# A change to a kernel

A Trainium2 kernel in raw Bass. Each change is traced through the code before it is run; then its result is given, and at the end why.

## The inputs

From the reference program:

~~~python
D_MODEL = 1024
BATCH = 1
SEQ = 256
DEPTH = 1
HEAD_DIM = 64
A_GROUPS = 4
A_WIDTH = A_GROUPS * HEAD_DIM
CHUNK = 128
B_HEADS = 6
B_WIDTH = B_HEADS * HEAD_DIM
DIL_PAIRS = ((128, 1), (512, 4), (2048, 16))
C_HEADS_PER_GROUP = 2
C_GROUPS = len(DIL_PAIRS)
C_HEADS = C_GROUPS * C_HEADS_PER_GROUP
C_WIDTH = C_HEADS * HEAD_DIM
C_DILATIONS = tuple(d for (w, d) in DIL_PAIRS for _ in range(C_HEADS_PER_GROUP))
N_OFFSETS = DIL_PAIRS[0][0] // DIL_PAIRS[0][1] + 1
MIX_WIDTH = A_WIDTH + B_WIDTH + C_WIDTH
IN_WIDTH = 2 * A_WIDTH + 3 * B_WIDTH + 3 * C_WIDTH
Q_BLOCK = 128
D_FF = 2816
CONV_WIDTH = 3
ROPE_THETA = 10000.0
EPS = 1e-6
N_MOD = 6
DEPTH_2 = 2
GRID_W = 64
N_HEADS = 16
N_KV_HEADS = 4
HEAD_DIM_2 = D_MODEL // N_HEADS
GROUP = N_HEADS // N_KV_HEADS
ATTN_QKV = N_HEADS * HEAD_DIM_2 + 2 * N_KV_HEADS * HEAD_DIM_2
GLA_HEADS = 4
GLA_DK = D_MODEL // 2 // GLA_HEADS
GLA_DV = D_MODEL // GLA_HEADS
GLA_QK = GLA_HEADS * GLA_DK
GLA_V = GLA_HEADS * GLA_DV
def setup_inputs(seed=0):
    out = dict(first_inputs(seed))
    for name, value in second_inputs(seed + 1).items():
        if name != "x":
            out[name + "_2"] = value
    return out
def setup_inputs(seed=0):
    import zlib
    import numpy as np
    out = dict(_drawn_inputs(seed))
    spreads = {}
    factors = {'g_sgu': 3.627,
     'conv_b': 2.971,
     'attn_q_norm_2': 8.0,
     'attn_k_norm_2': 6.744,
     'gla_b_gate_2': 3.091,
     'gla_out_norm_2': 3.114}
    for name, (base, spread) in spreads.items():
        noise = np.random.default_rng([zlib.crc32(name.encode()), seed]).standard_normal(out[name].shape)
        drawn = base * np.exp(spread * noise) if base else spread * noise
        out[name] = __import__('jax').numpy.asarray(drawn.astype(out[name].dtype))
    for name, factor in factors.items():
        out[name] = (out[name] * factor).astype(out[name].dtype)
    return out
~~~

## The kernel

This version passes the check below. Parts that the changes do not touch are left out, as marked.

~~~python
from contextlib import ExitStack
import numpy as np
import concourse.bass as bass
from concourse import mybir
ALU = mybir.AluOpType
ACT = mybir.ActivationFunctionType
AX = mybir.AxisListType
F32 = mybir.dt.float32
F32R = mybir.dt.float32r
P = 128
D = 1024
S = 256
KT = D // P
TT = S // P
HD = 64
EPS = 1e-6
D_FF = 2816
FF_STEPS = D_FF // S
MLP_STEPS = 4 * D // S
GLA_IN = 3104
CHUNK = KT * S
RAW_SLOTS = 4
SPLIT_SLOTS = 3
SP3 = 3 * P
# ... lines 25 to 42 stand in the diff
    {"conv_w0": 22 * 2, "conv_w1": 22 * 2},
    {"conv_w2": 22 * 2, "conv_b": 22 * 2},
]
COL_AT, N_COLS = {}, 0
for _rows in ROWS:
    for _name, _n in _rows.items():
        COL_AT[_name] = N_COLS
        N_COLS += _n
def constants():
# ... lines 52 to 78 left out
    out["after"], out["twice"] = np.tile(k > q, (1, TT)), np.tile(1.0 + (k == q), (1, TT))
# ... lines 80 to 82 left out
    out["inv_freq"] = inv[r % 32][:, None]
    out["eps"] = np.full((P, 1), EPS)
# ... lines 85 to 99 stand in the diff
    for layer in range(2):
# ... lines 101 to 108 left out
LOAD_OF = {key: n for n, key in enumerate(STREAM)}
# ... lines 110 to 146 stand in the diff
    for n in range(4):
        s += [("project", "wo", n)] + ([("squares", 4, n)] if n < 3 else [])
    for layer in range(2):
# ... lines 150 to 160 stand in the diff
                  ("head_norm", 2), ("head_norm", 3)]
            s += [("split", 7, k) for k in range(KT)]
# ... lines 163 to 180 left out
def build(nc, a, out, known):
    marks, banks, counts, sems = {}, {}, {}, {}
    ctx = ExitStack()
    with ctx:
        def sb(name, shape, dt=F32):
# ... lines 186 to 190 left out
        def mark(name, *event, by=1):
            counts[name] = counts.get(name, 0) + by
            assert (name, *event) not in marks, (name, event)
            marks[(name, *event)] = (name, counts[name])
            return sem(name), by
        def same(event, as_event):
            assert event not in marks, event
            marks[event] = marks[as_event]
        def at(*event):
            name, value = (event[0], 1) if known is None else known[0][event]
            return sem(name), value
# ... lines 202 to 204 left out
        const = sb("const", [P, CONST_COLS])
        rows = sb("rows", [P, len(ROWS), P])
        cols = sb("cols", [P, N_COLS])
        mod = sb("mod", [P, 48])
        gain = sb("gain", [P, 4, KT])
        c_act = sb("c_act", [P, KT])
        ada = sb("ada", [P, 2, D])
# ... lines 212 to 218 left out
        work = sb("work", [P, 8, S])
        arena = sb("arena", [P, 48 * S])
# ... lines 221 to 224 left out
        pos_i = sb("pos_i", [P, S], mybir.dt.int32)
# ... lines 226 to 230 left out
        def cst(name):
            o, w = CONST_AT[name]
            return const[:, o:o + w]
        def col(name, i=0, n=1):
            return cols[:, COL_AT[name] + i:COL_AT[name] + i + n]
# ... lines 236 to 243 left out
        def take(pe, *job):
            b = ring["set"][ring["n"] % len(ring["set"])]
            ring["n"] += 1
            if b in ring["last"]:
                pe.wait_ge(*evacuated(*ring["last"][b]))
            ring["last"][b] = job
            banks[job] = b
            return psum[b]
        def bank(*job):
            return psum[0 if known is None else known[1][job]]
        u_t, v_tok, v_nrm = area(0, 2), area(2, 2), area(4, 2)
        bqz, bk_t = area(6, 6), area(12, 3)
# ... lines 256 to 266 stand in the diff
            o = h * SP3 if h < 4 else 27 * S + (h - 4) * SP3
            return arena[:, o:o + SP3]
        ff_g, ff_v, ff_s = area(0, 2), area(2, 2), area(4, 2)
        aqz, ak_dup, v2 = area(6, 16), area(22, 4), area(26, 2)
        att_p = area(28, 6).rearrange("p (b q) s -> p b q s", b=3)
        att_pt = area(34, 4).rearrange("p (b q) s -> p b q s", b=2)
# ... lines 273 to 281 left out
        x_rows = work[:, :, :].rearrange("p n s -> p (n s)").rearrange("p (t c) -> p t c", t=TT)
# ... lines 283 to 349 left out
        def _(act):
            done = {"hi": 0}
            def weights_upto(n):
                while done["hi"] <= min(n, len(SPLITS) - 1):
                    m = done["hi"]
                    r = LOAD_OF[SPLITS[m]]
                    act.wait_ge(*landed(r))
                    if m >= SPLIT_SLOTS:
                        act.wait_ge(*at("chunk_used", m - SPLIT_SLOTS))
                    act.activation(halved(w_hi, m % SPLIT_SLOTS, SPLITS[m]), halved(raw, r % RAW_SLOTS, SPLITS[m]),
                                   ACT.Copy).then_inc(*mark("w_hi", m))
                    done["hi"] += 1
# ... lines 362 to 374 left out
            def squares(i, n):
                for k in (2 * n, 2 * n + 1):
                    act.wait_ge(*at("x_new", i, k))
                    act.activation(work[:, k, :], x_t[:, k, :], ACT.Square).then_inc(*mark("square", i, k))
            def total(i):
                act.wait_ge(*at("job", "sum", i))
                dst = rstd_x if i == 3 else rstd
                act.activation(dst[:, :], bank("sum", i)[:, 0:S], ACT.Sqrt, scale=1.0 / D, bias=cst("eps"))\
                    .then_inc(*mark("act_read", "sum", i))
            def copy(job, dst, func=ACT.Copy, **kw):
# ... lines 385 to 439 stand in the diff
                        high(SET_OF_NORM[i], k, y_t[:, k, :], ACT.Identity, bias=mod[:, 24 * i + k:24 * i + k + 1])
            def take_in(n):
                ahead(("in", n))
                for m in range(2):
# ... lines 444 to 463 stand in the diff
                act.wait_ge(*at("v_sum", 0))
                act.activation(small[:, 8:16], small[:, 0:8], ACT.Sqrt, scale=1.0 / HD, bias=cst("eps"))\
# ... lines 466 to 473 stand in the diff
                act.wait_ge(*at("stick_act", h, 1))
                act.activation(stick(h), stick(h), ACT.Ln, bias=cst("one")).then_inc(*mark("stick_act", h, 2))
            def stick_b(h):
                act.wait_ge(*at("stick_tail", h))
                act.activation(stick(h), bank("stick", h)[:, 0:SP3], ACT.Exp).then_inc(*mark("act_read", "stick", h))
            def win_a(h):
# ... lines 480 to 484 left out
            def win_b():
                act.wait_ge(*at("win_rel", 0))
                act.activation(small[:, 64:76], small[:, 64:76], ACT.Exp).then_inc(*mark("win_factor", 0))
            def win_c(h):
                act.wait_ge(*at("job", "win_t", h))
# ... lines 490 to 495 stand in the diff
                    act.wait_ge(*at("job", "gate", i, f))
                    if i > 0:
                        act.wait_ge(*at("ff_product", i - 1, f))
                    act.activation(ff_g[:, f, :], bank("gate", i, f)[:, 0:S], ACT.Identity,
                                   scale=col("conv_w2", 2 * i + f), bias=col("conv_b", 2 * i + f))\
                        .then_inc(*mark("ff_newest", "gate", i, f))
                ahead(("val", i))
                for f in range(2):
# ... lines 504 to 506 left out
                    act.activation(ff_v[:, f, :], bank("val", i, f)[:, 0:S], ACT.Identity,
                                   scale=col("conv_w2", 22 + 2 * i + f), bias=col("conv_b", 22 + 2 * i + f))\
# ... lines 509 to 563 left out
            def att_b(h):
                act.wait_ge(*at("job", "att_t", h))
                if h >= 2:
                    act.wait_ge(*at("att_pv", h - 2))
                act.activation(att_pt[:, h % 2, :, :], bank("att_t", h)[:, :].rearrange("p (k s) -> p k s", k=TT),
                               ACT.Copy).then_inc(*mark("act_read", "att_t", h))
# ... lines 570 to 625 left out
            def head_norm(h):
                act.wait_ge(*at("job", "gla_sum", h))
                act.activation(work[:, h, :], bank("gla_sum", h)[:, 0:S], ACT.Sqrt, scale=1.0 / S, bias=cst("eps"))\
                    .then_inc(*mark("act_read", "gla_sum", h))
            def finish():
                act.wait_ge(*at("w_lo", len(SPLITS) - 1))
                for j in (1, 3):
# ... lines 633 to 639 stand in the diff
                     "k_a": k_a, "k_b": k_b, "k_c": k_c, "q_scale": q_scale, "att_a": att_a, "att_b": att_b,
                     "mlp_up": mlp_up, "mlp_act": mlp_act, "gla": gla, "gla_in": gla_in, "gate": gate, "mix": mix,
# ... lines 642 to 646 left out
        def _(dve):
            def split(idx, k):
# ... lines 649 to 669 left out
            def rescale(i):
                dve.wait_ge(*at("rstd", i))
                dve.wait_ge(*at("low", SET_OF_NORM[3], KT - 1))
                for k in range(KT):
                    dve.scalar_tensor_tensor(out=x_t[:, k, :], in0=x_t[:, k, :], scalar=col("g_final", k),
                                             in1=rstd[:, :], op0=ALU.mult, op1=ALU.mult).then_inc(*mark("x_new", 3, k))
# ... lines 676 to 694 stand in the diff
                dve.wait_ge(*at("reduce", 0))
                dve.tensor_scalar(angle[:, 4, :], angle[:, 0, :], cst("inv_freq"), None, ALU.mult)\
# ... lines 697 to 711 left out
                                         op0=ALU.mult, op1=ALU.max).then_inc(*mark("reduce", 7))
# ... lines 713 to 718 stand in the diff
                        .then_inc(*(mark("dve_read", "w_sp", 0) if g == 3 else mark("w_sp_masked", g)))
            def ada_step(p, q):
                r = LOAD_OF[("ada", p, q)]
                dve.wait_ge(*landed(r))
                if q == 0:
                    dve.wait_ge(*at("c_act", 0))
                    if p >= 2:
                        dve.wait_ge(*at("job", "mod", p - 2))
                for kk in range(2):
                    k = 2 * q + kk
                    src = wview(raw, r % RAW_SLOTS, 2)[:, kk, :]
# ... lines 730 to 736 left out
                if q == 3:
                    dve.wait_ge(*at("job", "mod", p))
                    dve.tensor_tensor(mod[:, KT * p:KT * p + KT], bank("mod", p)[:, 0:KT], col("b_ada", KT * p, KT),
# ... lines 740 to 755 stand in the diff
            def scaled(i):
                dve.wait_ge(*at("rstd", i))
                g = {0: gain[:, 0, :], 1: gain[:, 1, :], 7: col("final_norm", 0, KT)}[i]
                if i in (0, 1):
                    dve.wait_ge(*at("gains", i))
# ... lines 761 to 771 left out
            def rope(t):
# ... lines 773 to 780 left out
                dve.tensor_tensor(work[:, 1, :], bank("rope", t)[:, 0:S], angle[:, 0, :], ALU.mult)\
                    .then_inc(*mark("dve_read", "rope", t))
                dve.wait_ge(*at("dve_read", "rope", t))
# ... lines 784 to 789 left out
                else:
# ... lines 791 to 797 stand in the diff
                dve.tensor_reduce(small[:, 0:8], sq.rearrange("p t (g c) -> p (t g) c", c=HD), AX.X, ALU.add)\
# ... lines 799 to 806 left out
            def gate_mix():
                dve.wait_ge(*at("b_sp_landed", 3))
                for m in range(2):
# ... lines 810 to 816 stand in the diff
                                             op0=ALU.mult, op1=ALU.add).then_inc(*mark("dve_read", "gated", m))
# ... lines 818 to 822 left out
            def before():
                return cst("before").rearrange("p (o c) -> p o c", o=1).broadcast_to([P, 2, P])
            def stick_a(h):
# ... lines 826 to 836 left out
                dve.tensor_copy(y_t[:, 2 + m, :], bank("stick_o", m)[:, 0:S]).then_inc(*mark("dve_read", "stick_o", m))
# ... lines 838 to 900 left out
                    dve.tensor_tensor(gain_qkv[:, :], col("g_final", 0, KT), col("norm_mix", 0, KT), ALU.mult)\
# ... lines 902 to 907 left out
                        dve.scalar_tensor_tensor(out=buf[:, f, 1:S], in0=c[:, 0:S - 1], scalar=col("conv_w1", t),
                                                 in1=buf[:, f, 1:S], op0=ALU.mult, op1=ALU.add)\
                            .then_inc(*mark("ff_middle", kind, i, f))
                        dve.wait_ge(*at("ff_middle", kind, i, f))
                        dve.scalar_tensor_tensor(out=buf[:, f, 2:S], in0=c[:, 0:S - 2], scalar=col("conv_w0", t),
                                                 in1=buf[:, f, 2:S], op0=ALU.mult, op1=ALU.add)\
# ... lines 914 to 943 left out
            def add_down(*key):
                i = 2 if key[0] == "down" else 5 + 2 * key[1]
                for k in range(KT):
                    acc = psum[4 + k // 2][:, (k % 2) * S:(k % 2 + 1) * S]
                    dve.wait_ge(*at("summed", *key, k | 1))
                    if key[0] == "down":
                        ins = dve.scalar_tensor_tensor(out=x_t[:, k, :], in0=acc, scalar=gain[:, 3, k:k + 1],
                                                       in1=x_t[:, k, :], op0=ALU.mult, op1=ALU.add)
                    else:
                        ins = dve.tensor_tensor(x_t[:, k, :], acc, x_t[:, k, :], ALU.add)
                    ins.then_inc(*mark("x_new", i, k))
                    if k % 2:
                        same(("dve_read", "acc", *key, 4 + k // 2), ("x_new", i, k))
# ... lines 957 to 978 left out
                dve.tensor_tensor(k_x[:, t, :], bank("qkv", 3, t)[:, 0:S], rstd_x[:, :], ALU.mult)\
# ... lines 980 to 985 left out
                dve.scalar_tensor_tensor(out=k_x[:, t, :], in0=k_x[:, t, :], scalar=col("k_norm"),
                                         in1=k_rms[:, t, :], op0=ALU.mult, op1=ALU.mult).then_inc(*mark("k_normed", t))
# ... lines 988 to 1008 left out
            def att_a(h):
                o = 8 * (h % 3)
                dve.wait_ge(*at("job", "att", h))
                if h >= 3:
                    dve.wait_ge(*at("act_read", "att", h - 3))
                dve.tensor_reduce(small[:, o:o + 2], bank("att", h)[:, :].rearrange("p (q s) -> p q s", q=TT),
                                  AX.X, ALU.max).then_inc(*mark("att_red", h))
# ... lines 1016 to 1022 stand in the diff
                dve.wait_ge(*at("att_rden", h))
                for q in range(TT):
                    pr = att_p[:, h % 3, q, :]
                    dve.tensor_scalar(pr, pr, small[:, o + 6 + q:o + 7 + q], None, ALU.mult)\
                        .then_inc(*mark("att_scaled", h, q))
# ... lines 1028 to 1031 left out
            def gla(n):
# ... lines 1033 to 1064 left out
                dve.tensor_tensor_scan(work[:, 4, :], cst("scan_fwd"), work[:, 2, :], 0.0, ALU.mult, ALU.add)\
                    .then_inc(*mark("gate_sum", h, 0))
                dve.tensor_tensor_scan(work[:, 5, ::-1], cst("scan_bwd")[:, ::-1], work[:, 3, ::-1], 0.0,
                                       ALU.mult, ALU.add).then_inc(*mark("gate_sum", h, 1))
# ... lines 1069 to 1102 left out
                dve.tensor_tensor(dst, dst, blocks3(cst("twice")), ALU.mult).then_inc(*mark("paired", h))
# ... lines 1104 to 1108 left out
            def head_norm(h):
# ... lines 1110 to 1112 left out
                for m in range(2):
                    j = 2 * h + m
                    dve.wait_ge(*at("gla_gate", j))
                    dve.tensor_tensor(gr[:, j, :], gr[:, j, :], work[:, h, :], ALU.mult).then_inc(*mark("gate_all", j))
# ... lines 1117 to 1121 left out
            def finish():
                dve.wait_ge(*at("w_lo", len(SPLITS) - 1))
# ... lines 1124 to 1135 stand in the diff
                if step[0] in steps:
                    steps[step[0]](*step[1:])
        @block.tensor
        def _(pe):
# ... lines 1140 to 1171 left out
            def project_chunk(idx, key, tile=feature_tile, n=2):
                if key in FIRST_USE and tile is feature_tile and n == 2:
                    slot = weights(key)
                    dst = [take(pe, *key, m)[:, 0:S] for m in range(n)]
                    for k in range(KT):
                        operand(idx, k)
                        for m in range(n):
                            w = [wview(b, slot, KT)[:, k, m * P:m * P + P] for b in (w_hi, w_lo)]
                            ins = three(dst[m], w, (h_hi[:, k, :], h_lo[:, k, :]), k == 0, k == KT - 1)
                            if k == KT - 1:
                                ins.then_inc(*mark("job", *key, m))
                else:
# ... lines 1184 to 1198 stand in the diff
                    for kk in range(2):
# ... lines 1200 to 1211 stand in the diff
                    pe.wait_ge(*at("ada_added", p, 3))
# ... lines 1213 to 1216 left out
                    ins.then_inc(*mark("job", "mod", p))
            def root(i):
                dst = take(pe, "sum", i)[:, 0:S]
                for k in range(KT):
                    pe.wait_ge(*at("square", i, k))
# ... lines 1222 to 1228 stand in the diff
                    .then_inc(*mark("job", "rope", t))
            def gate_mix():
                pe.wait_ge(*at("v_normed", 0))
                pe.wait_ge(*at("dve_read", "w_sp", 0))
                for m in range(2):
                    dst = take(pe, "gated", m)
                    for g in range(2):
                        for t in range(TT):
                            f = (2 * m + g) * HD
                            ins = pe.matmul(dst[64 * g:64 * g + 64, t * P:t * P + P], v_nrm[:, t, f:f + HD],
# ... lines 1239 to 1245 stand in the diff
                pe.matmul(dst[:, S:SP3], k[:, P:S], bqz[:, h, P:S], start=False, stop=False, skip_group_check=True)\
                    .then_inc(*mark("job", "stick", h))
            def stick_b(h):
# ... lines 1249 to 1319 left out
            def add_down(*key):
                for b in range(4, 8):
                    ring["last"][b] = ("acc", *key, b)
                ring["set"] = range(8)
            def qkv(n):
                project_chunk(3, ("qkv", n), token_tile if n == 4 else feature_tile)
# ... lines 1326 to 1363 left out
            def att_b(h):
                pe.wait_ge(*at("att_scaled", h, 1))
                dst = take(pe, "att_t", h)
                for q in range(TT):
                    for k in range(TT):
                        ins = pe.transpose(dst[:, k * S + q * P:k * S + q * P + P],
                                           att_p[:, h % 3, q, k * P:k * P + P], cst("ident"))
                ins.then_inc(*mark("job", "att_t", h))
# ... lines 1372 to 1389 left out
                    project_chunk(6, ("gla", n), token_tile if 5 <= n < 9 else feature_tile)
# ... lines 1391 to 1426 left out
            def finish():
                for j in range(4):
                    dst = take(pe, "turned", j)
                    for n in range(4):
                        k = 4 * (j % 2) + n
                        pe.wait_ge(*at("y_normed", k))
# ... lines 1433 to 1439 stand in the diff
                     "k_c": k_c, "total": total, "r_cols": r_cols, "att_a": att_a, "att_b": att_b, "att_o": att_o,
# ... lines 1441 to 1464 left out
~~~

## The check

Each version is built for the chip and then run in the instruction-level simulator with its race detector on. The run must end, and the outputs must be finite and agree with the reference within bounds. A version can fail by a data race, a semaphore race, a deadlock, NaN or inf, wrong values, a read of memory that it has not written, or a refusal by the build. The simulator fills memory that was never written with NaN and refuses most reads of bytes that still belong to an earlier tile.

## Change 1, to the kernel above

~~~diff
--- before.py
+++ after.py
@@ -25,18 +25,20 @@
 MAGIC = 12582912.0
 TWO_PI = (6.28125, 0.0019350051879882812, 3.0199159819e-07)
 PI_BELOW = 3.1415925
-IN_COLS = [1664, 1920, 2176, 0, 256, 512, 768, 1024, 1280, (1536, 2432), 2560]
+IN_COLS = [1664, 1920, 2176, 512, 768, 1024, 0, 256, 1280, (1536, 2432), 2560]
+IN_U, IN_V = 6, 7
 QKV = [0, 1, 2, 4, 5, 3]
 GLA = [12, 0, 1, 2, 3, 4, 5, 6, 7, 8, 9, 10, 11]
 CONST_W = {
-    "ident": P, "ones": P, "tail": P, "tail_all": P, "before": P, "window": 3 * SP3, "upto": P,
+    "ident": P, "ones": P, "inv_freq": 1, "eps": 1, "one": 1, "tail": P, "tail_all": P, "before": P, "window": 3 * SP3, "upto": P,
     "rope_swap": P, "axial_swap": P, "axial_cos": S, "axial_sin": S, "head_mean": P,
-    "head_pick": 2, "after": S, "twice": S, "scan_fwd": S, "scan_bwd": S, "inv_freq": 1, "eps": 1, "one": 1,
+    "head_pick": 2, "after": S, "twice": S, "scan_fwd": S, "scan_bwd": S,
 }
 CONST_AT, CONST_COLS = {}, 0
 for _name, _w in CONST_W.items():
     CONST_AT[_name] = (CONST_COLS, _w)
     CONST_COLS += _w
+FIRST_CONST = CONST_AT["tail"][0]
 ROWS = [
     {"c": 8, "b_ada": 48, "g_mix": 8, "g_ffn": 8, "g_final": 8, "g_sgu": 2},
     {"norm_mix": 16, "norm_mlp": 16, "final_norm": 8, "b_gate": 8, "out_norm": 2, "q_norm": 1, "k_norm": 1},
@@ -85,15 +87,15 @@
     out["one"] = np.ones((P, 1))
     return np.ascontiguousarray(np.concatenate([np.asarray(out[n], f) for n in CONST_W], 1))
 def weight_stream():
-    ada = [("ada", p, q) for p in range(2, 6) for q in range(4)]
-    s = [("ada", p, q) for p in range(2) for q in range(4)]
+    ada = [("ada", p, q) for p in range(2, 5) for q in range(4)]
+    s = [("ada", p, q) for p in (1, 0) for q in range(4)]
     for n in range(11):
         s.append(("in", n))
-        if n >= 3:
-            s.append(ada.pop(0))
+        s += [ada.pop(0)] if n > 0 else []
     s += [("out", 0), ("out", 1)] + ada + [("out", 2), ("out", 3)]
     for i in range(FF_STEPS + 1):
         s += [("gate", i), ("val", i)] if i < FF_STEPS else []
+        s += [("ada", 5, i - 1)] if 1 <= i <= 4 else []
         s += [("down", i - 1)] if i > 0 else []
     s += [("qkv", n) for n in range(6)]
     s += [("wo", n) for n in range(4)]
@@ -110,37 +112,40 @@
 SPLITS = [key for key in STREAM if key[0] != "ada"]
 SPLIT_OF = {key: n for n, key in enumerate(SPLITS)}
 def schedule():
-    ada = [("ada", p, q) for p in range(2, 6) for q in range(4)]
-    s = [("setup",)] + [("ada", p, q) for p in range(2) for q in range(4)] + [("gains", 0)]
-    s += [("root", 0), ("scaled", 0)]
-    extra = {1: [("rope", 0)], 2: [("rope", 1), ("rope", 2)], 3: [("rope", 3), ("rope", 4)],
-             4: [("rope", 5), ("v_norm",)], 8: [("gate_mix",), ("stick_a", 0)], 9: [("win_a", 0), ("stick_a", 1)]}
+    ada = [("ada", p, q) for p in range(2, 5) for q in range(4)]
+    s = [("setup",), ("ada", 1, 0), ("ada", 1, 1), ("turn_x",), ("ada", 1, 2), ("root", 0), ("ada", 1, 3)]
+    s += [("ada", 0, q) for q in range(4)] + [("gains", 0), ("scaled", 0), ("angles",)]
+    extra = {1: [("rope", 0), ("rope", 1)], 2: [("rope", 2), ("rope", 3)], 3: [("rope", 4), ("rope", 5)],
+             4: [("more_rows",), ("win_a", 0), ("win_a", 1)],
+             5: [("win_a", 2), ("stick_a", 0)],
+             6: [("stick_a", 1), ("stick_b", 0), ("win_a", 3)],
+             7: [("v_norm",), ("stick_a", 2), ("stick_b", 1), ("win_a", 4)],
+             8: [("stick_a", 3), ("stick_b", 2), ("win_a", 5)],
+             9: [("win_b",), ("gate_mix",), ("stick_a", 4), ("stick_b", 3), ("win_c", 0), ("win_c", 1)],
+             10: [("stick_a", 5), ("stick_b", 4), ("win_d", 0), ("stick_c", 0), ("win_c", 2), ("win_c", 3),
+                  ("stick_b", 5), ("win_d", 1), ("stick_c", 1), ("win_c", 4), ("win_c", 5), ("stick_c", 2),
+                  ("win_d", 2)]}
     for n in range(11):
         s.append(("in", n))
+        s += [ada.pop(0)] if n > 0 else []
         s += extra.get(n, [])
-        if n >= 3:
-            s.append(ada.pop(0))
-    s += [("stick_b", 0), ("win_a", 1), ("stick_a", 2), ("stick_b", 1), ada.pop(0), ("win_a", 2), ("stick_c", 0),
-          ("stick_a", 3), ("stick_b", 2), ada.pop(0), ("win_a", 3), ("stick_a", 4), ("stick_b", 3), ada.pop(0),
-          ("stick_c", 1), ("win_a", 4), ("stick_a", 5), ("stick_b", 4), ada.pop(0), ("win_a", 5), ("stick_b", 5),
-          ("win_b",), ada.pop(0), ("stick_c", 2)]
-    for m in range(3):
-        s += [("win_c", 2 * m), ("win_c", 2 * m + 1), ada.pop(0), ("win_d", m)]
+    s += ada
     s += [("gains", 1)] + [("split", 1, k) for k in range(KT)]
     s += [("project", "out", n) for n in range(4)]
     s += [("root", 1), ("scaled", 1)]
     for i in range(FF_STEPS + 1):
         s += [("ff_up", i)] if i < FF_STEPS else []
+        s += [("ada", 5, i - 1)] if 1 <= i <= 4 else []
         s += [("down", "down", i - 1)] if i > 0 else []
-    s += [("add_down", "down"), ("unscaled", 3)] + [("squares", 2, n) for n in range(4)] + [("tree", 2)]
+    s += [("gains", 2), ("add_down", "down"), ("unscaled", 3)] + [("squares", 2, n) for n in range(4)] + [("tree", 2)]
     s += [("qkv", 0), ("total", 2), ("rescale", 2)] + [("squares", 3, n) for n in range(4)] + [("tree", 3)]
-    s += [("q_a", 0), ("q_a", 1), ("qkv", 1), ("q_b", 0), ("q_b", 1), ("q_a", 2), ("q_a", 3), ("total", 3),
-          ("r_cols", 3), ("qkv", 2), ("q_b", 2), ("q_b", 3), ("q_a", 4), ("q_a", 5), ("qkv", 3), ("k_a", 0),
+    s += [("q_a", 0), ("q_a", 1), ("qkv", 1), ("q_b", 0), ("q_b", 1), ("q_a", 2), ("q_a", 3), ("qkv", 2), ("total", 3),
+          ("q_b", 2), ("q_b", 3), ("q_a", 4), ("q_a", 5), ("qkv", 3), ("r_cols", 3), ("k_a", 0),
           ("k_a", 1), ("q_b", 4), ("q_b", 5), ("qkv", 4), ("k_b", 0), ("k_b", 1), ("qkv", 5), ("k_c", 0),
           ("k_c", 1), ("q_a", 6), ("q_a", 7), ("q_b", 6), ("q_b", 7), ("q_scale",)]
     s += [("att_a", 0), ("att_a", 1)]
     for h in range(16):
-        s += [("att_a", h + 2)] if h < 14 else []
+        s += [("att_scale", h)] + ([("att_a", h + 2)] if h < 14 else [])
         s += [("att_b", h)] + ([("att_o", h - 1)] if h else [])
         s += [("att_c", h // 2 - 1), ("split", 4, h // 2 - 1)] if h >= 2 and h % 2 == 0 else []
     s += [("att_o", 15), ("att_c", 7), ("split", 4, 7)]
@@ -150,11 +155,11 @@
         i = 4 + 2 * layer
         if layer == 1:
             s += [("unscaled", 5)] + [("squares", 5, n) for n in range(4)] + [("tree", 5)]
-            s += [("gla", 0), ("gla", 1), ("total", 5), ("r_cols", 5)]
+            s += [("gla", 0), ("gla", 1), ("total", 5)]
             s += [("gla_in", 0), ("gla_in", 1), ("gla", 2), ("gla_in", 2), ("gate", 0), ("gla", 3), ("gla_in", 3),
-                  ("gate", 1), ("gla", 4), ("gla_in", 4), ("gate", 2), ("gla", 5), ("gla_in", 5), ("gate", 3)]
-            s += [("keys", 0), ("keys", 1), ("gla", 6), ("gla_in", 6), ("mix", 0), ("keys", 2), ("gla", 7),
-                  ("gla_in", 7), ("mix", 1), ("keys", 3), ("gla", 8), ("gla_in", 8), ("gla", 9), ("gla_in", 9),
+                  ("gate", 1), ("gla", 4), ("gla_in", 4), ("gate", 2), ("r_cols", 5), ("gla", 5), ("gla_in", 5), ("gate", 3)]
+            s += [("keys", 0), ("keys", 1), ("gla", 6), ("gla_in", 6), ("keys", 2), ("gla", 7), ("mix", 0),
+                  ("gla_in", 7), ("keys", 3), ("gla", 8), ("mix", 1), ("gla_in", 8), ("gla", 9), ("gla_in", 9),
                   ("mixed", 0), ("mix", 2), ("gla", 10), ("gla_in", 10), ("head_sum", 0), ("mixed", 1), ("mix", 3),
                   ("gla", 11), ("head_sum", 1), ("head_norm", 0), ("head_norm", 1), ("mixed", 2), ("gla_in", 11),
                   ("mixed", 3), ("head_sum", 2), ("gla", 12), ("head_sum", 3), ("gla_in", 12),
@@ -256,11 +261,13 @@
         vals = arena[:, 15 * S:21 * S].rearrange("p (t c) -> p t c", t=TT)
         cqk, cqz, ck_t = area(21, 6), area(27, 6), area(33, 3)
         w_sp_r = arena[:, 21 * S:23 * S].rearrange("p (g s) -> p g s", g=4)
-        w_sp_t = arena[:, 36 * S:38 * S].rearrange("p (g s) -> p g s", g=4)
+        w_sp_t = arena[:, 46 * S:48 * S].rearrange("p (g s) -> p g s", g=4)
         angle = area(38, 6)
         b_sp_b = arena[:, 45 * S:46 * S].rearrange("p (m s) -> p m s", m=2)
         def stick(h):
-            return arena[:, 21 * S + (h % 4) * SP3:21 * S + (h % 4 + 1) * SP3]
+            if h < 4:
+                return arena[:, 21 * S + h * SP3:21 * S + (h + 1) * SP3]
+            return work[:, 6 * (h - 4):6 * (h - 4) + 2, :].rearrange("p n s -> p (n s)")[:, 0:SP3]
         def win_p(h):
             return arena[:, 36 * S + h * SP3:36 * S + (h + 1) * SP3]
         def win_pt(h):
@@ -385,55 +392,59 @@
                 act.wait_ge(*at("job", *job))
                 act.activation(dst, bank(*job)[:, 0:S], func, **kw).then_inc(*mark("act_read", *job))
             def setup():
-                act.dma_start(const[:, :], a["const"]).then_inc(*mark("const_landed", 0, by=16))
-                at_row = 0
-                src = {"c": a["c"].rearrange("o (n p) -> (o n) p", p=P),
-                       "b_ada": a["b_ada"].rearrange("o (n p) -> (o n) p", p=P),
-                       "g_mix": a["g_mix"].rearrange("o (n p) -> (o n) p", p=P),
-                       "g_ffn": a["g_ffn"].rearrange("o (n p) -> (o n) p", p=P),
-                       "g_final": a["g_final"].rearrange("(n p) -> n p", p=P),
-                       "g_sgu": a["g_sgu"].rearrange("o (n p) -> (o n) p", p=P),
-                       "norm_mix": a["norm_mix_2"].rearrange("o (n p) -> (o n) p", p=P),
-                       "norm_mlp": a["norm_mlp_2"].rearrange("o (n p) -> (o n) p", p=P),
-                       "final_norm": a["final_norm_2"].rearrange("(n p) -> n p", p=P),
-                       "b_gate": a["gla_b_gate_2"][0].rearrange("o (n p) -> (o n) p", p=P),
-                       "out_norm": a["gla_out_norm_2"].rearrange("o (n p) -> (o n) p", p=P),
-                       "conv_w0": a["conv_w"][0, 0:1].rearrange("o (n p) -> (o n) p", p=P),
-                       "conv_w1": a["conv_w"][0, 1:2].rearrange("o (n p) -> (o n) p", p=P),
-                       "conv_w2": a["conv_w"][0, 2:3].rearrange("o (n p) -> (o n) p", p=P),
-                       "conv_b": a["conv_b"].rearrange("o (n p) -> (o n) p", p=P)}
-                for j, names in enumerate(ROWS):
+                def load_rows(j):
                     at_row = 0
-                    for name, n in names.items():
+                    for name, n in ROWS[j].items():
                         if name in ("q_norm", "k_norm"):
                             g = a[f"attn_{name}_2"]
-                            act.dma_start(rows[at_row:at_row + 1, j, 0:HD], g).then_inc(*mark("rows_landed", name, 0, by=16))
-                            act.dma_start(rows[at_row:at_row + 1, j, HD:P], g).then_inc(*mark("rows_landed", name, 1, by=16))
+                            for e in range(2):
+                                act.dma_start(rows[at_row:at_row + 1, j, e * HD:(e + 1) * HD], g)\
+                                    .then_inc(*mark(f"rows{j}_landed", name, e, by=16))
                         else:
-                            act.dma_start(rows[at_row:at_row + n, j, :], src[name])\
-                                .then_inc(*mark("rows_landed", name, by=16))
+                            src = {"g_mix": "g_mix", "g_ffn": "g_ffn", "g_final": "g_final", "norm_mix": "norm_mix_2",
+                                   "norm_mlp": "norm_mlp_2", "final_norm": "final_norm_2",
+                                   "out_norm": "gla_out_norm_2"}.get(name, name)
+                            if name == "b_gate":
+                                v = a["gla_b_gate_2"][0]
+                            elif name.startswith("conv_w"):
+                                v = a["conv_w"][0, int(name[-1]):int(name[-1]) + 1]
+                            else:
+                                v = a[src]
+                            v = v.rearrange("(n p) -> n p", p=P) if len(v.shape) == 1 else \
+                                v.rearrange("o (n p) -> (o n) p", p=P)
+                            act.dma_start(rows[at_row:at_row + n, j, :], v)\
+                                .then_inc(*mark(f"rows{j}_landed", name, by=16))
                         at_row += n
-                    if j == 0:
-                        act.dma_start(x_rows, a["x"][0].rearrange("(t p) c -> p t c", p=P))\
-                            .then_inc(*mark("x_landed", 0, by=16))
+                act.dma_start(const[:, 0:FIRST_CONST], a["const"][:, 0:FIRST_CONST])\
+                    .then_inc(*mark("const_landed", 0, by=16))
+                load_rows(0)
+                act.dma_start(x_rows, a["x"][0].rearrange("(t p) c -> p t c", p=P)).then_inc(*mark("x_landed", 0, by=16))
+                act.dma_start(pos_i[:, :], a["positions"].broadcast_to([P, S])).then_inc(*mark("pos_landed", 0, by=16))
+                act.wait_ge(*at("cols", 0))
+                act.activation(c_act[:, :], col("c", 0, KT), ACT.Silu).then_inc(*mark("c_act", 0))
+                act.dma_start(const[:, FIRST_CONST:], a["const"][:, FIRST_CONST:])\
+                    .then_inc(*mark("more_const_landed", 0, by=16))
+                for j in range(1, len(ROWS)):
+                    load_rows(j)
                 act.dma_start(w_sp_r, a["w_sp"][0].rearrange("g t s -> t g s")).then_inc(*mark("w_sp_landed", 0, by=16))
-                act.dma_start(pos_i[:, :], a["positions"].broadcast_to([P, S])).then_inc(*mark("pos_landed", 0, by=16))
                 for g in range(4):
                     act.dma_start(b_sp_b[64 * (g % 2):64 * (g % 2) + 64, g // 2, :],
                                   a["b_sp"][0, g:g + 1, :].broadcast_to([64, P])).then_inc(*mark("b_sp_landed", g, by=16))
-                act.wait_ge(*at("cols", 0))
-                act.activation(c_act[:, :], col("c", 0, KT), ACT.Silu).then_inc(*mark("c_act", 0))
+                act.preload_act_table_set("sqrt_and_others")
+            def angles():
                 for j in range(2):
                     act.wait_ge(*at("angle", j))
                     act.activation(angle[:, j, :], angle[:, 2 + j, :], ACT.Sin).then_inc(*mark("sine", j))
-                act.wait_ge(*at("x_new", 0, KT - 1))
-                weights_upto(2)
             def root(i):
+                if i == 0:
+                    act.wait_ge(*at("x_new", 0, KT - 1))
                 for k in range(KT):
                     act.wait_ge(*at("x_new", i, k))
                     act.activation(work[:, k, :], x_t[:, k, :], ACT.Square).then_inc(*mark("square", i, k))
                 copy(("sum", i), rstd[:, :], ACT.Sqrt, scale=1.0 / D, bias=cst("eps"))
             def scaled(i):
+                if i == 0:
+                    weights_upto(2)
                 if i in SET_OF_NORM:
                     for k in range(KT):
                         act.wait_ge(*at("normed", i, k))
@@ -444,20 +455,22 @@
                     job = ("in", n, m)
                     t = 2 * n + m
                     if n < 3:
+                        if t == 0:
+                            act.wait_ge(*at("job", "w_sp", 0))
                         copy(job, cqk[:, t, :], scale=0.125 if t < 3 else 1.0)
-                    elif n == 3:
+                    elif n == IN_U:
                         copy(job, u_t[:, m, :], ACT.Gelu_apprx_tanh)
-                    elif n == 4:
+                    elif n == IN_V:
                         copy(job, v_tok[:, m, :], ACT.Gelu_apprx_tanh)
-                    elif n < 8 and t - 10 < 3:
+                    elif n < 6 and t - 6 < 3:
                         act.wait_ge(*at("job", *job))
                         act.wait_ge(*at("zeroed", 0))
-                        act.activation(bqz[0:64, 2 * (t - 10), :], bank(*job)[0:64, 0:S], ACT.Copy, scale=0.125)\
-                            .then_inc(*mark("b_q", t - 10))
-                        act.activation(bqz[64:128, 2 * (t - 10) + 1, :], bank(*job)[64:128, 0:S], ACT.Copy,
+                        act.activation(bqz[0:64, 2 * (t - 6), :], bank(*job)[0:64, 0:S], ACT.Copy, scale=0.125)\
+                            .then_inc(*mark("b_q", t - 6))
+                        act.activation(bqz[64:128, 2 * (t - 6) + 1, :], bank(*job)[64:128, 0:S], ACT.Copy,
                                        scale=0.125).then_inc(*mark("act_read", *job))
-                    elif n < 8:
-                        copy(job, bk_t[:, t - 13, :])
+                    elif n < 6:
+                        copy(job, bk_t[:, t - 9, :])
                     else:
                         copy(job, vals[:, m, (n - 8) * S:(n - 7) * S])
             def v_norm():
@@ -466,8 +479,7 @@
                     .then_inc(*mark("v_root", 0))
             def stick_a(h):
                 act.wait_ge(*at("job", "stick", h))
-                if h >= 4:
-                    act.wait_ge(*at("job", "stick_o", (h - 4) // 2))
+                act.preload_act_table_set("natural_log_exp_and_others")
                 act.activation(stick(h), bank("stick", h)[:, 0:SP3], ACT.Abs).then_inc(*mark("stick_act", h, 0))
                 act.wait_ge(*at("stick_act", h, 0))
                 act.activation(stick(h), stick(h), ACT.Exp, scale=-1.0).then_inc(*mark("stick_act", h, 1))
@@ -490,6 +502,10 @@
                 act.activation(win_pt(h), bank("win_t", h)[:, 0:SP3], ACT.Copy).then_inc(*mark("act_read", "win_t", h))
             def project(kind, n):
                 ahead((kind, n))
+                if n == 0:
+                    act.preload_act_table_set("sqrt_and_others")
+            def add_down(*key):
+                act.preload_act_table_set("sqrt_and_others")
             def ff_up(i):
                 ahead(("gate", i))
                 for f in range(2):
@@ -633,7 +649,8 @@
                     act.wait_ge(*at("job", "turned", j))
                     act.activation(y_rows[:, j // 2, 512:1024], bank("turned", j)[:, :], ACT.Copy)\
                         .then_inc(*mark("y_half", j))
-            steps = {"setup": setup, "root": root, "scaled": scaled, "split": split, "unscaled": unscaled,
+            steps = {"setup": setup, "angles": angles, "add_down": add_down, "root": root, "scaled": scaled,
+                     "split": split, "unscaled": unscaled,
                      "squares": squares, "total": total, "in": take_in, "v_norm": v_norm,
                      "stick_a": stick_a, "stick_b": stick_b, "win_a": win_a, "win_b": win_b, "win_c": win_c,
                      "project": project, "ff_up": ff_up, "down": down, "qkv": qkv, "q_a": q_a,
@@ -676,19 +693,25 @@
             def r_cols(i):
                 dve.wait_ge(*at("job", "r_cols", i))
                 dve.tensor_copy(r_col[:, :], bank("r_cols", i)[:, 0:TT]).then_inc(*mark("dve_read", "r_cols", i))
+            def columns(j):
+                dve.wait_ge(*at("job", "rows", j))
+                o = COL_AT[next(iter(ROWS[j]))]
+                n = sum(ROWS[j].values())
+                dve.tensor_copy(cols[:, o:o + n], bank("rows", j)[:, 0:n]).then_inc(*mark("dve_read", "rows", j))
+                same(("cols", j), ("dve_read", "rows", j))
             def setup():
-                for j in range(len(ROWS)):
-                    dve.wait_ge(*at("job", "rows", j))
-                    o = COL_AT[next(iter(ROWS[j]))]
-                    n = sum(ROWS[j].values())
-                    dve.tensor_copy(cols[:, o:o + n], bank("rows", j)[:, 0:n]).then_inc(*mark("dve_read", "rows", j))
-                    same(("cols", j), ("dve_read", "rows", j))
+                columns(0)
+            def more_rows():
+                for j in range(1, len(ROWS)):
+                    columns(j)
+            def turn_x():
                 for j in range(4):
                     dve.wait_ge(*at("job", "x", j))
                     dve.tensor_copy(x_t[:, 2 * j:2 * j + 2, :], bank("x", j)[:, :].rearrange("p (k s) -> p k s", k=2))\
                         .then_inc(*mark("dve_read", "x", j))
                     for k in (2 * j, 2 * j + 1):
                         same(("x_new", 0, k), ("dve_read", "x", j))
+            def angles():
                 dve.wait_ge(*at("pos_landed", 0))
                 dve.wait_ge(*at("const_landed", 0))
                 dve.tensor_copy(angle[:, 0, :], pos_i[:, :]).then_inc(*mark("reduce", 0))
@@ -713,6 +736,7 @@
                 dve.wait_ge(*at("reduce", 7))
                 dve.tensor_scalar(angle[:, 3, :], angle[:, 3, :], -1.0, float(np.pi / 2), ALU.mult, ALU.add)\
                     .then_inc(*mark("angle", 1))
+                dve.wait_ge(*at("more_const_landed", 0))
                 for g in range(4):
                     dve.wait_ge(*at("job", "w_sp", 0))
                     dve.tensor_tensor(w_sp_t[:, g, :], bank("w_sp", 0)[:, g * P:(g + 1) * P], cst("upto"), ALU.mult)\
@@ -740,16 +764,19 @@
                                       ALU.add).then_inc(*mark("dve_read", "mod", p))
             def gains(n):
                 if n == 0:
-                    dve.wait_ge(*at("dve_read", "mod", 1))
+                    dve.wait_ge(*at("dve_read", "mod", 0))
                     dve.scalar_tensor_tensor(out=gain[:, 0, :], in0=mod[:, 8:16], scalar=1.0, in1=col("g_mix", 0, KT),
                                              op0=ALU.add, op1=ALU.mult).then_inc(*mark("gains", 0))
-                else:
-                    dve.wait_ge(*at("dve_read", "mod", 5))
+                elif n == 1:
+                    dve.wait_ge(*at("dve_read", "mod", 4))
                     dve.scalar_tensor_tensor(out=gain[:, 1, :], in0=mod[:, 32:40], scalar=1.0,
                                              in1=col("g_ffn", 0, KT), op0=ALU.add, op1=ALU.mult)\
                         .then_inc(*mark("gains", 1))
                     dve.tensor_scalar(gain[:, 2, :], mod[:, 16:24], 1.0, None, ALU.add).then_inc(*mark("gains", 2))
+                else:
+                    dve.wait_ge(*at("dve_read", "mod", 5))
                     dve.tensor_scalar(gain[:, 3, :], mod[:, 40:48], 1.0, None, ALU.add).then_inc(*mark("gains", 3))
+                    dve.wait_ge(*at("gains", 3))
             def root(i):
                 dve.wait_ge(*at("act_read", "sum", i))
                 dve.reciprocal(rstd[:, :], rstd[:, :]).then_inc(*mark("rstd", i))
@@ -791,7 +818,7 @@
                     dve.tensor_tensor(ck_t[:, t - 3, :], work[:, 0, :], work[:, 1, :], ALU.add)\
                         .then_inc(*mark("roped", t, 2))
             def v_norm():
-                dve.wait_ge(*at("act_read", "in", 4, 1))
+                dve.wait_ge(*at("act_read", "in", IN_V, 1))
                 sq = work[:, 2:4, :]
                 dve.tensor_tensor(sq, v_tok, v_tok, ALU.mult).then_inc(*mark("v_square", 0))
                 dve.wait_ge(*at("v_square", 0))
@@ -810,7 +837,7 @@
                     dve.wait_ge(*at("job", "gated", m))
                     if m == 0:
                         dve.wait_ge(*at("low", 0, KT - 1))
-                        dve.wait_ge(*at("act_read", "in", 3, 1))
+                        dve.wait_ge(*at("act_read", "in", IN_U, 1))
                     dve.scalar_tensor_tensor(out=blocks3(work[:, 4 + m, :]), in0=blocks3(bank("gated", m)[:, 0:S]),
                                              scalar=col("g_sgu", m),
                                              in1=b_sp_b[:, m:m + 1, :].broadcast_to([P, TT, P]),
@@ -1016,7 +1043,7 @@
                 dve.wait_ge(*at("att_red", h))
                 dve.scalar_tensor_tensor(out=small[:, o + 2:o + 4], in0=small[:, o:o + 2], scalar=-1.0,
                                          in1=q_mean[:, :, h], op0=ALU.mult, op1=ALU.mult).then_inc(*mark("att_max", h))
-            def att_b(h):
+            def att_scale(h):
                 o = 8 * (h % 3)
                 dve.wait_ge(*at("act_read", "att", h))
                 dve.reciprocal(small[:, o + 6:o + 8], small[:, o + 4:o + 6]).then_inc(*mark("att_rden", h))
@@ -1124,12 +1151,13 @@
                 for j in (0, 2):
                     dve.wait_ge(*at("job", "turned", j))
                     dve.tensor_copy(y_rows[:, j // 2, 0:512], bank("turned", j)[:, :]).then_inc(*mark("y_rows", j))
-            steps = {"setup": setup, "ada": ada_step, "gains": gains, "root": root, "scaled": scaled, "rope": rope,
+            steps = {"setup": setup, "more_rows": more_rows, "turn_x": turn_x, "angles": angles, "ada": ada_step,
+                     "gains": gains, "root": root, "scaled": scaled, "rope": rope,
                      "v_norm": v_norm, "gate_mix": gate_mix, "stick_a": stick_a, "stick_b": stick_b,
                      "stick_c": stick_c, "win_a": win_a, "win_b": win_b, "win_d": win_d, "split": split,
                      "unscaled": unscaled, "tree": tree, "total": total, "rescale": rescale, "r_cols": r_cols,
                      "project": project, "ff_up": ff_up, "mlp_act": mlp_act, "add_down": add_down, "q_b": q_b,
-                     "k_a": k_a, "k_b": k_b, "k_c": k_c, "q_scale": q_scale, "att_a": att_a, "att_b": att_b,
+                     "k_a": k_a, "k_b": k_b, "k_c": k_c, "q_scale": q_scale, "att_a": att_a, "att_scale": att_scale,
                      "att_c": att_c, "gla": gla, "gla_in": gla_in, "gate": gate, "keys": keys, "mix": mix,
                      "mixed": mixed, "head_norm": head_norm, "finish": finish}
             for step in schedule():
@@ -1184,15 +1212,19 @@
                     for m in range(n):
                         tile(idx, key, m)
                 used(key, ("job", *key, n - 1))
+            def turn_rows(j):
+                n = sum(ROWS[j].values())
+                last = list(ROWS[j])[-1]
+                pe.wait_ge(*(at(f"rows{j}_landed", last, 1) if last == "k_norm" else at(f"rows{j}_landed", last)))
+                pe.transpose(take(pe, "rows", j)[:, 0:n], rows[0:n, j, :], cst("ident")[0:n, 0:n])\
+                    .then_inc(*mark("job", "rows", j))
             def setup():
                 pe.wait_ge(*at("const_landed", 0))
-                ident = cst("ident")
-                for j in range(len(ROWS)):
-                    n = sum(ROWS[j].values())
-                    if j == 0:
-                        pe.wait_ge(*at("rows_landed", "conv_b"))
-                    pe.transpose(take(pe, "rows", j)[:, 0:n], rows[0:n, j, :], ident[0:n, 0:n])\
-                        .then_inc(*mark("job", "rows", j))
+                turn_rows(0)
+            def more_rows():
+                for j in range(1, len(ROWS)):
+                    turn_rows(j)
+            def turn_x():
                 pe.wait_ge(*at("x_landed", 0))
                 for j in range(4):
                     dst = take(pe, "x", j)
@@ -1200,12 +1232,13 @@
                         for t in range(TT):
                             k = 2 * j + kk
                             ins = pe.transpose(dst[:, kk * S + t * P:kk * S + t * P + P],
-                                               x_rows[:, t, k * P:k * P + P], ident)
+                                               x_rows[:, t, k * P:k * P + P], cst("ident"))
                     ins.then_inc(*mark("job", "x", j))
+            def angles():
                 pe.wait_ge(*at("w_sp_landed", 0))
                 dst = take(pe, "w_sp", 0)
                 for g in range(4):
-                    ins = pe.transpose(dst[:, g * P:(g + 1) * P], w_sp_r[:, g, :], ident)
+                    ins = pe.transpose(dst[:, g * P:(g + 1) * P], w_sp_r[:, g, :], cst("ident"))
                 ins.then_inc(*mark("job", "w_sp", 0))
             def ada_step(p, q):
                 if q == 3:
@@ -1222,7 +1255,7 @@
                     ins = pe.matmul(dst, cst("ones"), work[:, k, :], start=(k == 0), stop=(k == KT - 1))
                 ins.then_inc(*mark("job", "sum", i))
             def take_in(n):
-                project_chunk(0, ("in", n), token_tile if n == 4 or n >= 8 else feature_tile)
+                project_chunk(0, ("in", n), token_tile if n >= IN_V else feature_tile)
             def rope(t):
                 pe.wait_ge(*at("act_read", "in", t // 2, t % 2))
                 pe.matmul(take(pe, "rope", t)[:, 0:S], cst("rope_swap"), cqk[:, t, :], start=True, stop=True)\
@@ -1239,7 +1272,7 @@
                                             w_sp_t[:, 2 * m + g, :], start=True, stop=True, skip_group_check=True)
                     ins.then_inc(*mark("job", "gated", m))
             def stick_a(h):
-                pe.wait_ge(*at("act_read", "in", 7, 1))
+                pe.wait_ge(*at("act_read", "in", 5, 1))
                 dst = take(pe, "stick", h)
                 k = bk_t[:, h // 2, :]
                 pe.matmul(dst[:, 0:S], k[:, 0:P], bqz[:, h, :], start=True, stop=False, skip_group_check=True)
@@ -1433,7 +1466,8 @@
                         ins = pe.transpose(dst[:, n * P:n * P + P], y_t[:, k, (j // 2) * P:(j // 2) * P + P],
                                            cst("ident"))
                     ins.then_inc(*mark("job", "turned", j))
-            steps = {"setup": setup, "ada": ada_step, "root": root, "in": take_in, "rope": rope,
+            steps = {"setup": setup, "more_rows": more_rows, "turn_x": turn_x, "angles": angles, "ada": ada_step,
+                     "root": root, "in": take_in, "rope": rope,
                      "gate_mix": gate_mix, "stick_a": stick_a, "stick_b": stick_b, "stick_c": stick_c,
                      "win_a": win_a, "win_c": win_c, "win_d": win_d, "project": project, "ff_up": ff_up,
                      "mlp_up": mlp_up, "down": down, "add_down": add_down, "qkv": qkv, "q_b": q_b, "k_b": k_b,
~~~

### Trace

1. Hunks in the diff's order.
   - `IN_COLS`, `IN_U`, `IN_V`: the input projection is reordered.
   - `CONST_W`: `inv_freq`, `eps`, `one` move forward, and `FIRST_CONST` is where `tail` starts.
   - Stream and schedule: ada parts run 1, 0, 2..4, with part 5 inside the feed-forward. The stick, window and rope steps move earlier.
   - Arena: `w_sp_t` moves to 46S..48S, and `stick(4)`, `stick(5)` move into `work`.
   - ACT: constants load in two DMAs on `const_landed` and `more_const_landed`. Row semaphores are split per j, and table preloads are added.
   - ACT `take_in`: renumbered, with a wait on `("job","w_sp",0)`.
   - DVE: setup is split, a `more_const_landed` wait is added, gains come in three parts, and `att_b` becomes `att_scale`.
   - PE: setup is split, and the tile choice and stick wait are renumbered.

2. Row loads. `turn_rows(j)` waits on the last mark of `rows{j}_landed`. Marks accumulate on one semaphore per j, so for j=0 with six loads the value is 96. That total is met only when all six have landed. For j=1, `k_norm` is the last name and the wait uses event 1, the final increment. This closes.

3. Projection renumbering. The old order had u at n=3, v at 4 and b at 5..7, with `t - 10`. Now b is at n=3..5, so t=6..11: q is `t - 6` = 0..2 and k is `t - 9` = 0..2. Columns 512, 768, 1024 sit at n=3..5, 0 at 6 and 256 at 7. Token tiles are used for `n >= IN_V` = 7, which are v and the vals. PE stick waits `act_read in 5 1`, the last b copy. Consistent.

4. Ada order. `gains(0)` needs part 1. Part 0 is now last, and it waits `dve_read mod 0`. `gains(1)` reads `mod[:, 32:40]` (part 4) and `mod[:, 16:24]` (part 2) after mod 4. `gains(2)` precedes `add_down` and waits its own `gains 3`. In the feed-forward, stream and schedule both put `("ada", 5, i-1)` between val i and down i-1 for i=1..4. These agree.

5. Does w_sp collide? `w_sp_r` is at 21S..23S, the first two slots of `cqk`. ACT's first copy to `cqk` waits `("job","w_sp",0)`, so the transposes have read it. `w_sp_t` at 46S..48S clears `win_p(5)`, which ends at 45S, and `b_sp_b` at 45S..46S. Closed.

6. Stick slots. `stick(4)` is `work[:, 0:2]` and `stick(5)` is `work[:, 6:8]`. The removed wait on `stick_o` belonged to the modulo-4 reuse, which is gone. `v_norm` uses `work` 2:4 and `gate_mix` uses 4 and 5, so these do not overlap. Rope uses `work` 0 and 1 earlier. The window lines that should carry that order are left out.

7. Stick banks. Between the take for stick 3 and stick_b 3 on PE come window 5, two for in 9, two gated and stick 4. That is six takes of eight banks, so no take waits on a stick bank still pending. No cycle is seen here.

8. Split constants. `const_landed` now covers only `const[:, 0:FIRST_CONST]`: ident, ones, inv_freq, eps, one. Everything from `tail` on, `rope_swap` included, comes with the second DMA, which increments `more_const_landed`. The only wait on that new name is in DVE `angles`, just before the `upto` multiply. Left-out lines are unchanged and cannot name it. Every other reader must therefore be ordered through DVE work after that wait.

9. Is PE `rope(0)` so ordered? Its lines are `pe.wait_ge(*at("act_read", "in", t // 2, t % 2))` and then a matmul reading `cst("rope_swap")`. For t=0 the wait is on ACT's copy of in 0, tile 0. That copy waits for its job and for `("job","w_sp",0)`. PE marks the latter after `w_sp_landed`, before DVE masks anything, so it does not carry the DVE wait.

10. Could the bank wait carry it? With one take per job in the printed PE order: rows 0 is take 0, x takes 1..4, sum 0 takes 5, mod 1 takes 6, mod 0 takes 7, w_sp takes 8 (bank 0 with eight banks). In 0 takes 9, 10; in 1 takes 11, 12; `rope(0)` takes 13 and `rope(1)` takes 14. Bank 0 comes round only at take 16, in in 2. So `rope(0)` does not wait for `dve_read w_sp`. The mod take itself is on a left-out line, but rope is only five takes behind w_sp.

11. Could the weight stream carry it? DVE's first step after `angles` is ada (2,0), which frees STREAM entry 10 of four raw slots and so gates entry 14. In 0 and in 1 are entries 8 and 9, gated by entries 4 and 5. ACT's `weights_upto(2)` reaches in 2 at entry 11, gated by entry 7. The normalised input comes from `scaled`, before `angles` on DVE. None of these depends on the new wait.

12. Could DMA order carry it? The w_sp load is issued from ACT after the second constant load, and its landing does precede `rope(0)`. The Trainium skill's page on DMA bandwidth and descriptors says completion is not FIFO per issuing engine, and that only the full semaphore count, not an intermediate value, means all data has landed. So `w_sp_landed` proves nothing about `rope_swap`. The write of `const[:, FIRST_CONST:]` and PE's read are unordered.

13. What about u_t? `win_b` now precedes `gate_mix` on DVE, while `win_pt(0)` and `win_pt(1)` are written by ACT soon after. Assuming `win_pt(h)` starts at `h * SP3`, as the visible tail of that formula suggests, slots 0 and 1 cover `u_t` at 0..2S. ACT `win_c` waits only `("job","win_t",h)`. Previously gate_mix came before win_b in DVE order. The PE `win_c` waits are left out, so this stays a second possible race.

14. `att_scale` keeps the old body and precedes PE `att_b`, which waits `att_scaled h 1`. Moving `att_a(h+2)` after it reuses small slot `(h+2) % 3`, a different slot from h. This closes.

15. Weighing. The second constant load is fenced for DVE alone, and PE's `rope(0)` reads from it with no chain to that fence. This holds on every schedule as a missing order. If the bytes came late the matmul would read memory not yet written. The load is issued well before rope, so the values probably arrive and the race detector should object first. The u_t overlap comes later. The forecast is a data race on `const` between the second constants DMA and the rope matmul.

Verdict before the run: it fails with a data race (chance of passing: 14 in 100).

### Result

The version failed with a data race.

~~~text
RaceCondition: Single-core race (core 0)
READ(arena) without proper synchronization with prior op WRITE(arena) which is Activation instruction #117, but this READ is only synchronized with Activation instructions through #112.
Prior Instruction I-1021 : ACT Activation wait:S[job]>=54 out=[dt.float32@arena_set:[[12288, 128], [1, 384]]] in=[dt.float32@psum5_set:[[512, 128], [1, 384]], 0, 1, 0] func=ActivationFunctionType.Copy  update:S[act_read]++1
Current Instruction I-2717 : DVE TensorTensor wait:S[dve_read]>=26 out=[dt.float32@y_t_set:[[2048, 128], [1, 256]]] in=[dt.float32@work_set+1024:[[2048, 128], [1, 256]], dt.float32@arena_set:[[12288, 128], [1, 256]]] op=AluOpType.mult  update:S[full]++1
~~~

## Trying a fix

Step 13 found this: I-1021 is ACT's 384-column `win_pt(0)` copy, Activation #117. I-2717 is the `gate_mix` multiply reading 256 columns of `u_t`, synchronised only through #112. `gate_mix` must precede DVE `win_b`, whose `win_rel` gates ACT before every `win_c`.

~~~diff
--- before.py
+++ after.py
@@ -122,5 +122,5 @@
              7: [("v_norm",), ("stick_a", 2), ("stick_b", 1), ("win_a", 4)],
              8: [("stick_a", 3), ("stick_b", 2), ("win_a", 5)],
-             9: [("win_b",), ("gate_mix",), ("stick_a", 4), ("stick_b", 3), ("win_c", 0), ("win_c", 1)],
+             9: [("gate_mix",), ("win_b",), ("stick_a", 4), ("stick_b", 3), ("win_c", 0), ("win_c", 1)],
              10: [("stick_a", 5), ("stick_b", 4), ("win_d", 0), ("stick_c", 0), ("win_c", 2), ("win_c", 3),
                   ("stick_b", 5), ("win_d", 1), ("stick_c", 1), ("win_c", 4), ("win_c", 5), ("stick_c", 2),
~~~

ACT waits for `win_rel` in `win_b` before its window copies, and DVE likely marks it after both `gate_mix` reads once the steps are swapped. PE has no `win_b` step, so its bank order stays. The gated jobs need only `v_normed`, whose `v_norm` step stands earlier, and earlier evacuations, so no cycle appears. The remaining risk is a later race in `work`, `y_t` or the feed-forward that this one hid; a pass is more likely than not. Chance of passing: 80 in 100.

The patched version passed the check.

The run confirms that the swap closes the reported race and exposes no other; the patched version was not run on a chip. The patch cures the fault and gives up only the change's placing of `win_b` ahead of `gate_mix`. "`gate_mix` must precede" is too strong: a wait in ACT's `win_c` on the last `u_t` read would also serve. Where DVE marks `win_rel`, and that PE lacks a `win_b` step, rest on left-out lines.

## Why change 1 failed

The Trainium skill's overview page says that unsynchronised engines sharing memory are a real hazard; ACT may overwrite `u_t` only once DVE has read it. ACT's `at("job", "win_t", h)` shows no such tie by itself. Before the change `gate_mix` stood in `extra[8]`, long before `win_b`, so DVE's order likely carried it. Without that, the gate can take window data for `u_t`, and a chip could do the same (not run).

The trace in hindsight. The forecast of a data race came true by a wrong lead cause. Step 13 had the real one, but left it as a "second possible race", since the PE waits are left out.

Step 15 is false in its forecast: it named "a data race on `const`", and the message reports the `arena` pair. Its sentence "The u_t overlap comes later" is true of the schedule, since rope precedes `gate_mix`, but that later overlap is the one reported.

The lines that steps 8 to 12 read stand unchanged in the patched version, where only the order of two schedule steps differs, and the check passed there. Step 12 is false where it concludes that `w_sp_landed` "proves nothing about `rope_swap`". By the same page of the Trainium skill, an engine's semaphore increment lands only after every earlier write from that engine. Both loads are issued from ACT, the constants first, and both have 128 partitions on each side, so each uses all 16 engines. The full count of `w_sp_landed`, for which PE waits in `angles` before `rope(0)`, therefore covers the second constants load. A later load on fewer engines would not give this. Step 8's demand that every other reader be ordered through DVE's wait, and step 15's "missing order", fall with it. Step 10 rests on a left-out `mod` take and an initial ring of eight banks.

To carry over. When a schedule change moves a consumer past a step whose order protected a reused arena region, list every buffer aliased there (here `win_pt` over `u_t`) and find the wait that still orders the new writer after the last read.
